# A change to a kernel

A Trainium2 kernel in raw Bass for eight cores. Each change is traced through the code before it is run; then its result is given, and at the end why.

## The inputs

From the reference program:

~~~python
D_MODEL = 1024
BATCH = 8
SEQ = 4096
DEPTH = 1
MEM_TOKENS = 256
RMS_EPS = 1e-5
D_MIX = D_MODEL
HEAD_DIM = 64
ATTN_WIDTH = D_MIX // 2
N_Q_HEADS = ATTN_WIDTH // HEAD_DIM
N_KV_HEADS = 2
Q_PER_KV = N_Q_HEADS // N_KV_HEADS
WINDOW = 128
ATTN_BLOCK = 128
ROT_DIM = HEAD_DIM // 4
ROPE_THETA = 500000.0
MAX_POS_OFFSET = 2048
SSD_WIDTH = D_MIX - ATTN_WIDTH
SSD_HEAD_DIM = 64
SSD_HEADS = SSD_WIDTH // SSD_HEAD_DIM
SSD_GROUPS = 2
SSD_HEADS_PER_GROUP = SSD_HEADS // SSD_GROUPS
SSD_STATE = 128
SSD_CONV = 4
SSD_CHUNK = 128
SSD_CONV_DIM = SSD_WIDTH + 2 * SSD_GROUPS * SSD_STATE
DT_MIN = 0.001
DT_MAX = 0.1
SPLIT_POINTS = (
    ATTN_WIDTH,
    ATTN_WIDTH + N_KV_HEADS * HEAD_DIM,
    ATTN_WIDTH + 2 * N_KV_HEADS * HEAD_DIM,
    ATTN_WIDTH + 2 * N_KV_HEADS * HEAD_DIM + SSD_WIDTH,
    ATTN_WIDTH + 2 * N_KV_HEADS * HEAD_DIM + SSD_WIDTH + SSD_CONV_DIM,
)
IN_PROJ_DIM = SPLIT_POINTS[-1] + SSD_HEADS
XATTN_HEADS = 4
XATTN_HEAD_DIM = 128
N_GROUPS = 4
~~~

The reference program's inputs, by name, type and shape, before any split over the cores:

~~~text
x: float32 [8, 4096, 1024]
mem: float32 [8, 256, 1024]
positions: int32 [8, 4096]
mix_norm_w: float32 [1, 1024]
w_in: float32 [1, 1024, 2312]
attn_sinks: float32 [1, 8]
ssd_conv_w: float32 [1, 4, 1024]
ssd_conv_b: float32 [1, 1024]
ssd_dt_bias: float32 [1, 8]
ssd_a_log: float32 [1, 8]
ssd_d: float32 [1, 8]
attn_out_norm_w: float32 [1, 512]
ssd_out_norm_w: float32 [1, 512]
w_out: float32 [1, 1024, 1024]
xattn_norm_w: float32 [1, 1024]
mem_norm_w: float32 [1, 1024]
xattn_w_q: float32 [1, 1024, 512]
xattn_w_kv: float32 [1, 1024, 1024]
xattn_w_o: float32 [1, 512, 1024]
ffn_norm_w: float32 [1, 1024]
router_group_w: float32 [1, 1024, 4]
router_group_b: float32 [1, 4]
router_expert_w: float32 [1, 1024, 32]
router_expert_b: float32 [1, 32]
expert_w_gate: float32 [1, 32, 1024, 256]
expert_w_up: float32 [1, 32, 1024, 256]
expert_w_down: float32 [1, 32, 256, 1024]
final_norm_w: float32 [1024]
~~~

## The kernel

This version passes the check below. Parts that the changes do not touch are left out, as marked.

~~~python
import numpy as np
import concourse.bass as bass
import concourse.mybir as mybir
from concourse.bass_utils import run_bass_kernel_spmd
F32 = mybir.dt.float32
BF16 = mybir.dt.bfloat16
I32 = mybir.dt.int32
AF = mybir.ActivationFunctionType
ALU = mybir.AluOpType
PI = float(np.pi)
D = 1024
NCORES = 8
SEQ = 4096
MEMT = 256
C_MIXW, C_XAW, C_MEMW, C_FFNW, C_CONVB, C_CONVW, C_INVF, C_MXN, NCOL = 0, 8, 16, 24, 32, 40, 72, 73, 81
# ... lines 16 to 18 left out
NRING = 11
OOB = 1 << 20
# ... lines 21 to 25 left out
class Sched:
    def __init__(self, nc):
        self.nc = nc
        self.eng = {"pe": nc.tensor, "act": nc.scalar, "dve": nc.vector,
                    "pool": nc.gpsimd, "sp": nc.sync}
# ... lines 31 to 48 left out
    def _model(self, e, reads, writes, dur, dma=False, occ=0.1, nb=0):
# ... lines 50 to 56 left out
        if dma:
            self.dfree = max(self.dfree, t) + nb / 190e3
            fin = max(fin, self.dfree + 2.0)
        self.efree[e] = t + occ if dma else fin
# ... lines 61 to 98 left out
    def start_of(self, it):
# ... lines 100 to 102 left out
        elif kind == "dma":
            e, reads, writes, nb = a[0], a[4], a[5], it[2].get("not_before", 0.0)
# ... lines 105 to 114 left out
    def emit(self, items):
        self.collect = None
        for (kind, a, kw) in items:
            if kind == "op":
                self.op(*a)
            elif kind == "dma":
                kw = dict(kw)
                nb = kw.pop("not_before", None)
                self.dma(*a, **kw)
# ... lines 124 to 127 left out
    def op(self, e, fn, reads=(), writes=(), cost=0.5):
# ... lines 129 to 134 left out
        waits = list(self.defer.values())
# ... lines 136 to 150 left out
    def dma(self, q, out, in_, key, reads=(), writes=(), **kw):
        if self.collect is not None:
            self.collect.append(("dma", (q, out, in_, key, reads, writes), kw))
            return
        nb = 1
        for d_ in out.shape:
            nb *= int(d_)
        nb *= 2 if out.dtype == BF16 else 4
        self._model(q, reads, writes, 2.0 + nb / 150e3, dma=True, occ=(0.65 if q == "pool" else 0.4),
                    nb=nb * (1.5 if q == "pool" else 1.0))
        dk = ("d", key)
        if dk not in self.dsem:
            self.dsem[dk] = self.nc.alloc_semaphore("d_%d" % len(self.dsem))
            self.dcnt[dk] = 0
        self._deps(q, reads, writes)
        ins = self.eng[q].dma_start(out=out, in_=in_, **kw)
        self.dcnt[dk] += 16
        ins.then_inc(self.dsem[dk], 16)
        self.vc[(dk, self.dcnt[dk])] = dict(self.waited[q])
        self._record((dk, self.dcnt[dk]), reads, writes)
    def idma(self, fn, key, reads=(), writes=()):
# ... lines 172 to 174 left out
        self._model("pool", reads, writes, 4.0, dma=True, occ=1.2)
        dk = ("d", key)
        if dk not in self.dsem:
            self.dsem[dk] = self.nc.alloc_semaphore("d_%d" % len(self.dsem))
# ... lines 179 to 191 left out
    def finish(self, q="sp"):
# ... lines 193 to 237 left out
def _build(T, chk):
    assert T % 512 == 0
    NCH = T // 128
    NST = T // 512
# ... lines 242 to 245 left out
    def din(name, shape, dt=F32):
        return nc.dram_tensor(name, list(shape), dt, kind="ExternalInput").ap()
    x_d = din("x", [T, D])
    mem_d = din("mem", [MEMT, D])
    pos_d = din("pos", [128, T // 16], I32)
    wf_d = din("wf", [14 * 128, 1024])
    wt_d = din("wt", [128, 8 * 648])
    wo_d = din("wo", [D, D])
    xq_d = din("xq", [D, 512])
    xkv_d = din("xkv", [D, 1024])
# ... lines 256 to 260 left out
    cols_d = din("cols", [128, NCOL])
# ... lines 262 to 268 left out
    wb_d = nc.dram_tensor("wbscr", [32 * 128, 6144], BF16).ap()
    tg_d = nc.dram_tensor("trigtab", [4, 8, T], F32).ap()
    sl_d = nc.dram_tensor("slots", [33 * REG, 2], I32).ap()
    _NC[0] = nc
    S = Sched(nc)
    A = Arena(nc, 207 * 1024)
    _chk = chk
    def chk(stage):
        try:
            _chk(stage)
        except Exception:
            S.finish("sp")
# ... lines 281 to 329 left out
    def ts(eng, out, in0, s1, s2, op0, op1, R, W):
        if op1 is None:
            S.op(eng, lambda e: e.tensor_scalar(out=out, in0=in0, scalar1=s1, scalar2=None, op0=op0), R, W,
                 cost=ecost(eng, out))
        else:
            S.op(eng, lambda e: e.tensor_scalar(out=out, in0=in0, scalar1=s1, scalar2=s2, op0=op0, op1=op1), R, W,
                 cost=ecost(eng, out))
# ... lines 337 to 344 left out
    def mm(lst, R, W):
        def f(e):
            first = None
            for (o, l, r, st, sp) in lst:
                i = e.matmul(o, lhsT=l, rhs=r, start=st, stop=sp)
                first = first or i
            return (first, i)
        c = sum(max(0.2, fsz(r) / 860.0) if l.dtype == F32 else max(0.09, fsz(r) / 1900.0)
                      for (o, l, r, st, sp) in lst)
        S.op("pe", f, R, W, cost=c)
    def tr(lst, idn, R, W):
        def f(e):
            first = None
            for (o, i_) in lst:
                i = e.transpose(out=o, in_=i_, identity=idn)
# ... lines 360 to 364 left out
    def memset(eng, ap, v, W):
        S.op(eng, lambda e: e.memset(ap, v), (), W)
    cols = A.alloc([NCOL], F32)
# ... lines 368 to 383 left out
    S.dma("sp", identf, ident_d, "identf", writes=["identf"])
    S.dma("sp", cols, cols_d, "cols", writes=["cols"])
    cp("dve", identb, identf, ["identf"], ["identb"])
    one_c = ones[:, 0:1]
    rotb = A.alloc([128], BF16)
    slv = sl_d.rearrange("(a p c) o -> a p (c o)", a=3, p=128)
    mball = A.alloc([4, 128], BF16)
    mbias = [mball[:, 0:2, :], mball[:, 2:4, :]]
    epsc = A.alloc([1], F32)
    nhalf = A.alloc([2], F32)
    chk(1)
    def rstd_chain(ss, rstd, inv_n, kss, krs):
        act(rstd, ss, AF.Ln, [kss, "epsc"], [krs], scale=inv_n, bias=epsc)
        act(rstd, rstd, AF.Exp, [krs], [krs], scale=-0.5)
    mark0 = A.off
    Wf = A.alloc([14, 8, 128], BF16)
    Wt = A.alloc([8, 648], BF16)
    Wo = A.alloc([8, 1024], BF16)
    def fold(W, src, st, kst, k, sc):
        n_ = fsz(W)
        S.dma("sp", st[:, 0:n_], src, "fold" + kst[0], writes=kst)
        if len(W.shape) == 2:
            ts("dve", W, st[:, 0:n_], sc, None, ALU.mult, None, kst + ["cols"], [k])
        else:
            tt("dve", W, st[:, 0:n_].rearrange("p (a b) -> p a b", a=8), sc, ALU.mult, kst + ["cols"], [k])
# ... lines 409 to 421 stand in the diff
            yield
            tt("dve", W, st[:, 0:8 * n_].rearrange("p (a b) -> p a b", a=8), mixw.to_broadcast([128, 8, n_]), ALU.mult,
               kst + ["cols"], [k])
# ... lines 425 to 442 stand in the diff
    xT = [A.alloc([8, 512], BF16) for _ in range(2)]
    COS = A.alloc([512], F32)
    SIN = A.alloc([512], F32)
    qTs = [A.alloc([4, 512], BF16) for _ in range(2)]
    kThs = [A.alloc([2, 640], BF16) for _ in range(2)]
    Vhs = [A.alloc([5, 2, 65], BF16) for _ in range(2)]
    rt1 = A.alloc([512], F32)
    rt2 = A.alloc([512], F32)
    qab = A.alloc([512], BF16)
    xpre = [A.alloc([515], F32) for _ in range(2)]
    halo = A.alloc([8, 3], F32)
    cacc = [A.alloc([512], F32) for _ in range(4)]
    xacts = [A.alloc([8, 512], BF16) for _ in range(2)]
    xsB2 = [A.alloc([768], BF16) for _ in range(2)]
    zss = [[A.alloc([512], BF16) for _ in range(4)] for _ in range(2)]
    dtts = [A.alloc([4, 8], F32) for _ in range(2)]
    das = [A.alloc([4, 8], F32) for _ in range(2)]
    edec = [A.alloc([3, 4, 8], F32) for _ in range(2)]
    dtds = [A.alloc([4, 8], F32) for _ in range(2)]
    Pb = [A.alloc([512], BF16) for _ in range(2)]
    attn = A.alloc([512], F32)
    mix = [A.alloc([1024], BF16) for _ in range(2)]
    mixT = A.alloc([8, 128], BF16)
    drhs = A.alloc([8, 128], F32)
    segc = A.alloc([8, 128], F32)
    cbm = A.alloc([2, 128], F32)
    MT = A.alloc([8, 128], BF16)
# ... lines 470 to 478 left out
    tgi = mixT.rearrange("p a b -> p (a b)").bitcast(F32)[:, 0:T // 16].bitcast(I32)
    S.dma("sp", tgi, pos_d, "posi", writes=["mixT"])
    S.dma("sp", trif, tri_d, "trif", writes=["trif"])
    S.dma("sp", rows[:, 0:R_FNW], rows_d[:, 0:R_FNW], "rows", writes=["rows"])
    xl0 = [(xin[0], "xin0"), (xin[1], "xin1"), (xrs[0], "xrs0"), (xrs[1], "xrs1")]
    for j in range(4):
        S.dma("sp", xl0[j][0], x_d[j * 128:(j + 1) * 128, :], xl0[j][1], writes=[xl0[j][1]])
    ts("dve", ntrf, trif, -1.0, 1.0, ALU.mult, ALU.add, ["trif"], ["ntrf"])
# ... lines 487 to 489 left out
    ts("dve", abc, abc, -1.0, None, ALU.mult, None, ["abc"], ["abc"])
    S.dma("sp", junk[:, 0:128], rotm_d, "junk", writes=["junk"])
    cp("dve", rotb, junk[:, 0:128], ["junk"], ["rotb"])
    ts("dve", mbias[0], trif.unsqueeze(1).to_broadcast([128, 2, 128]), -30000.0, None, ALU.mult, None,
       ["trif"], ["mbias"])
    ts("dve", mbias[1], trif.unsqueeze(1).to_broadcast([128, 2, 128]), 30000.0, -30000.0, ALU.mult, ALU.add,
# ... lines 496 to 501 left out
    Wkv = Wo
    memT = segc.rearrange("p a b -> p (a b)").bitcast(BF16).rearrange("p (a b) -> p a b", a=8)
    memx = A.view(off_y1, [1024], F32)
    memw = segc.rearrange("p a b -> p (a b)")
    memn = MT.rearrange("p a b -> p (a b)")
    KWKV, KMEMX, KMEMN, KMEMT = ["Wo"], ["y1", "y2_0"], ["MT"], ["segc0", "segc1"]
    memset("dve", Vm[:, :, :, 128:129], 1.0, ["Vm"])
    def memkv_gen():
        ssc, rsc = sm[:, 10:11], sm[:, 11:12]
        for m in range(2):
            S.dma("sp", memx, mem_d[m * 128:(m + 1) * 128, :], "memx", writes=KMEMX)
            yield
            act(junk, memx, AF.Square, KMEMX, ["junk", "mkss"], accum_out=ssc)
# ... lines 515 to 519 left out
            act(memn, memx, AF.Copy, KMEMX + ["mkrs"], KMEMN, scale=rsc)
# ... lines 521 to 526 left out
            tt("dve", memT[:, :, m * 128:(m + 1) * 128], pbb.rearrange("p (c t) -> p c t", c=8),
               cols[:, C_MEMW:C_MEMW + 8].unsqueeze(2).to_broadcast([128, 8, 128]), ALU.mult,
               [kb, "cols"], KMEMT)
            PSr(kb)
            yield
        for h in range(4):
            (pb, kb), = yield from PSa(1)
            mm([(pb[:, 0:256], Wkv[:, kc, h * 128:(h + 1) * 128], memT[:, kc, :], kc == 0, kc == 7) for kc in range(8)],
               KWKV + KMEMT, [kb])
# ... lines 536 to 539 left out
        for m in range(2):
            (pb, kb), = yield from PSa(1)
            mm([(pb, memT[:, kc, m * 128:(m + 1) * 128], Wkv[:, kc, 512:1024], kc == 0, kc == 7) for kc in range(8)],
               KWKV + KMEMT, [kb])
# ... lines 544 to 548 left out
    for q_ in range(2):
        memset("pool", Vhs[q_][:, :, :, 64:65], 1.0, ["Vh%d_%d" % (q_, c) for c in range(5)])
        memset("pool", kThs[q_], 0.0, ["kTh%d" % q_])
    def XT(s_):
        return ["xT%d_%d" % (s_ % 2, j) for j in range(4)]
    def run_streams(gens):
        live = list(gens)
        order = {id(g_): i_ for i_, g_ in enumerate(live)}
        pend = {}
        idle = 0
        while live or pend:
            moved = False
            for g_ in list(live):
                if id(g_) in pend:
                    continue
                S.collect = []
                try:
                    next(g_)
                except StopIteration:
                    live.remove(g_)
                got, S.collect = S.collect, None
                if got:
                    pend[id(g_)] = got
                    moved = True
            if pend:
                best = min(pend, key=lambda k: (round(S.start_of(pend[k][0]), 2), order[k]))
                S.emit(pend.pop(best))
                moved = True
            idle = 0 if moved else idle + 1
            assert idle < 10000, "stream scheduler stuck"
        assert not any(ps_busy), "PSUM bank leaked by a stream"
# ... lines 580 to 584 left out
    def rstd_p(ss, rstd, kss, krs):
        n_ = fsz(ss)
        ts("pool", rstd, ss, 1e-5, None, ALU.add, None, [kss], [krs])
# ... lines 588 to 590 left out
    def a1_gen(s_, j0):
        xt_ = xT[s_ % 2]
        yield from wait(("rope", s_ - 2), ("conv", s_ - 2, 0), ("conv", s_ - 2, 1), ("a3", s_ - 2))
        for j in (j0, j0 + 2):
# ... lines 595 to 599 left out
            if s_ > 0:
                S.dma("sp", xs_, x_d[n * 128:(n + 1) * 128, :], kx, writes=[kx])
# ... lines 602 to 615 left out
            FL[("a1", s_, j)] = True
    FL = {}
    def wait(*ks):
        while not all(FL.get(k) for k in ks):
            yield
    NCT = T // 16
    tgS = [t_[:, 0:NCT] for t_ in (rt1, rt2, attn, mixT.rearrange("p a b -> p (a b)").bitcast(F32))]
    def trig_all():
        KT = ["rt1", "rt2", "attn", "mixT"]
        ang, tga, tgr, out_ = tgS
        tgi = out_.bitcast(I32)
        cp("dve", ang, tgi, [KT[3]], [KT[0]])
        yield
        ts("dve", ang, ang, cols[:, C_INVF:C_INVF + 1], None, ALU.mult, None, [KT[0], "cols"], [KT[0]])
        yield
        for (rows_, shift) in (((0, 1), PI / 2), ((2, 3), 0.0)):
            ts("dve", tga, ang, shift, None, ALU.add, None, [KT[0]], [KT[1]])
            yield
            ts("dve", tgr, tga, 1.0 / (2 * PI), None, ALU.mult, None, [KT[1]], [KT[2]])
            yield
            cp("dve", tgi, tgr, [KT[2]], [KT[3]])
            yield
            cp("dve", tgr, tgi, [KT[3]], [KT[2]])
            yield
            stt("dve", tga, tgr, -2 * PI, tga, ALU.mult, ALU.add, [KT[2], KT[1]], [KT[1]])
            yield
            ts("dve", tga, tga, -PI, PI, ALU.max, ALU.min, [KT[1]], [KT[1]])
            yield
            for k in rows_:
                ov = mix[k // 2].bitcast(F32)[:, (k % 2) * 256:(k % 2) * 256 + NCT]
                ko = "mix%s%d" % ("AB"[k % 2], k // 2)
                act(ov, tga, AF.Sin, [KT[1]], [ko], scale=(-1.0 if k == 2 else 1.0))
                yield
                S.dma("sp", tg_d[k].rearrange("f (b c) -> (f b) c", b=16), ov, "tgw%d" % k, reads=[ko],
                      writes=["tg%d" % k])
                yield
        FL["trigall"] = True
    def trig_gen(s_):
        yield from wait(("rope", s_ - 1), "trigall")
        for (tab, ktab, k0) in ((COS, "COS", 0), (SIN, "SIN", 2)):
            for h in range(2):
                S.dma("sp", tab[h * 64:h * 64 + 16, :],
# ... lines 658 to 660 left out
        FL[("trig", s_)] = True
    def proj_fm(s_, c, pb, kb):
        xt_ = xT[s_ % 2]
        mm([(pb, Wf[:, c, kc, :], xt_[:, kc, :], kc == 0, kc == 7) for kc in range(8)],
           ["Wf%d" % c] + XT(s_), [kb])
        return pb, kb
    def rope_gen(s_):
        q_ = s_ % 2
        qT, kTh = qTs[q_], kThs[q_]
        kqT, kkT = "qT%d" % q_, "kTh%d" % q_
        yield from wait(("trig", s_), ("swa", s_ - 2), *[("a1", s_, j) for j in range(4)])
# ... lines 672 to 676 left out
        for (ca, outap, kout) in items:
            yield from wait(("wf", ca))
# ... lines 679 to 692 left out
        FL[("rope", s_)] = True
    def conv_gen(s_, par):
        yield from wait(("ssd", s_ - 2), *[("a1", s_, j) for j in range(4)])
        for c in range(par, 8, 2):
            hb = c // 4
            yield from wait(("silu", s_, 0) if hb else ("silu", s_ - 1, 1), ("wf", 6 + c))
# ... lines 699 to 712 left out
            ts("dve", ac, xp[:, 0:512], cols[:, C_CONVW + c * 4:C_CONVW + c * 4 + 1], None, ALU.mult, None,
               [kxp, "cols"], [kac])
            yield
            for jt in range(1, 4):
                stt("dve", ac, xp[:, jt:jt + 512], cols[:, C_CONVW + c * 4 + jt:C_CONVW + c * 4 + jt + 1], ac,
                    ALU.mult, ALU.add, [kxp, "cols", kac], [kac])
                yield
            FL[("cacc", s_, c)] = True
    def silu_gen(s_):
        q_ = s_ % 2
        xact, zs = xacts[q_], zss[q_]
        xt_ = xT[s_ % 2]
        yield from wait(("ssd", s_ - 2), "trigall", "wt", *[("a1", s_, j) for j in range(4)])
        for hb in range(2):
            yield from wait(*[("cacc", s_, hb * 4 + i) for i in range(3)])
            pz = yield from PSa(2)
            for i, j in enumerate((2 * hb, 2 * hb + 1)):
                mm([(pz[i][0], xt_[:, kc, j * 128:(j + 1) * 128], Wt[:, kc, 0:512], kc == 0, kc == 7) for kc in range(8)],
                   ["Wt", XT(s_)[j]], [pz[i][1]])
                yield
            yield from wait(*[("cacc", s_, hb * 4 + i) for i in range(4)])
            for c in range(hb * 4, hb * 4 + 4):
                act(xact[:, c, :], cacc[c % 4], AF.Silu, ["cacc%d" % (c % 4), "cols"], ["xact%d_%d" % (q_, c)],
                    bias=cols[:, C_CONVB + c:C_CONVB + c + 1])
            for i, j in enumerate((2 * hb, 2 * hb + 1)):
                act(zs[j], pz[i][0], AF.Silu, [pz[i][1]], ["zs%d_%d" % (q_, j)])
                PSr(pz[i][1])
            yield
            FL[("silu", s_, hb)] = True
        FL[("conv", s_, 0)] = FL[("conv", s_, 1)] = True
    def a3_gen(s_):
        q_ = s_ % 2
        dtt, Vh, da, dtd, ed = dtts[q_], Vhs[q_], das[q_], dtds[q_], edec[q_]
        kdt, kda, kdd, ked = "dt%d" % q_, "da%d" % q_, "dtd%d" % q_, "ed%d" % q_
        yield from wait(("swa", s_ - 2), ("ssd", s_ - 2), "wt", *[("a1", s_, j) for j in range(4)])
# ... lines 748 to 751 left out
        for j in range(4):
            tok = slice(j * 128, (j + 1) * 128)
            (p2, k2), = yield from PSa(1)
            mm([(p2[:, 0:136], xt_[:, kc, tok], Wt[:, kc, 512:648], kc == 0, kc == 7) for kc in range(8)],
               ["Wt", XT(s_)[j]], [k2])
            yield
            cp("dve", Vh[:, 1 + j, :, 0:64], p2[:, 0:128].rearrange("p (g d) -> p g d", g=2), [k2], ["Vh%d_%d" % (q_, 1 + j)])
# ... lines 759 to 778 left out
        FL[("a3", s_)] = True
    def swa_gen(s_):
        q_ = s_ % 2
        qT, kTh, Vh = qTs[q_], kThs[q_], Vhs[q_]
        kqT, kkT = "qT%d" % q_, "kTh%d" % q_
        yield from wait(("rope", s_), ("a3", s_))
        ssc, rsc = smA[:, 8:9], smA[:, 9:10]
        for j in range(4):
# ... lines 787 to 789 left out
            for g in range(2):
# ... lines 791 to 814 left out
                mm(lst, ["P0", "P1", "Vh%d_%d" % (q_, j), "Vh%d_%d" % (q_, j + 1)], [kO])
# ... lines 816 to 828 left out
            yield from wait(("op", n - 2))
            ts("dve", mix[j % 2][:, 0:512], attn, rsc, None, ALU.mult, None, ["attn", "swrs"], ["mixA%d" % (j % 2)])
            yield
            FL[("swa_c", n)] = True
        FL[("swa", s_)] = True
    def ssdF_gen(s_):
        p_ = s_ % 2
        xact, dtt, da, dtd = xacts[p_], dtts[p_], das[p_], dtds[p_]
        kd, kda, kdd = "dt%d" % p_, "da%d" % p_, "dtd%d" % p_
        XACT = ["xact%d_%d" % (p_, c) for c in range(8)]
        yield from wait(("a3", s_), "memkv")
        for j in range(4):
            n = s_ * 4 + j
            q_ = n % 2
            yield from wait(("ssdT", n - 2))
# ... lines 844 to 846 left out
            tt("pool", drhs, da[:, j, :].unsqueeze(2).to_broadcast([128, 8, 128]),
               trif.unsqueeze(1).to_broadcast([128, 8, 128]), ALU.mult, [kda, "trif"], ["drhs"])
            yield
            pR = yield from PSa(2)
            for hb in range(2):
                mm([(pR[hb][0], ntrf, drhs[:, hb * 4:(hb + 1) * 4, :].rearrange("p h l -> p (h l)"), True, True)],
                   ["ntrf", "drhs"], [pR[hb][1]])
# ... lines 854 to 859 left out
            yield from wait(("conv", s_, 0))
# ... lines 861 to 894 left out
            FL[("ssdF", n)] = True
    def ssdT_gen(s_):
        p_ = s_ % 2
        xact, zs = xacts[p_], zss[p_]
        XACT = ["xact%d_%d" % (p_, c) for c in range(8)]
        for j in range(4):
            n = s_ * 4 + j
            q_ = n % 2
            yield from wait(("ssdF", n))
# ... lines 904 to 906 left out
            ed, kec = edec[p_], "ed%d" % p_
# ... lines 908 to 930 left out
            tt("pool", y1f, y1f, zs[j], ALU.mult, ["y1", "zs%d_%d" % (p_, j)], ["y1"])
# ... lines 932 to 937 left out
            yield from wait(("op", n - 2))
            for g in range(2):
                ts("dve", mix[j % 2][:, 512 + g * 256:512 + (g + 1) * 256], y1f[:, g * 256:(g + 1) * 256],
                   smA[:, 14 + g:15 + g], None, ALU.mult, None, ["y1", "sdrs"], ["mixB%d" % (j % 2)])
                yield
            FL[("ssd_c", n)] = True
            FL[("ssdT", n)] = True
        FL[("ssd", s_)] = True
    def op_gen(s_):
        for j in range(4):
            n = s_ * 4 + j
            kx = "xrs%d" % (n % 2)
            xr = xrs[n % 2]
            S.dma("sp", xr, x_d[n * 128:(n + 1) * 128, :], kx, writes=[kx])
            yield
            yield from wait(("swa_c", n), ("ssd_c", n))
            (pb, kb), = yield from PSa(1)
            pbb = pb.bitcast(BF16)
            mx_ = mix[j % 2]
            tr([(pbb[:, c * 128:(c + 1) * 128], mx_[:, c * 128:(c + 1) * 128]) for c in range(8)], identb,
               ["mixA%d" % (j % 2), "mixB%d" % (j % 2), "identb"], [kb])
            yield
            FL[("op", n)] = True
            cp("act", mixT.rearrange("p c t -> p (c t)"), pbb, [kb], ["mixT"])
            PSr(kb)
            yield
            for hf in range(2):
                (po, ko), = yield from PSa(1)
                mm([(po, mixT[:, kc, :], Wo[:, kc, hf * 512:(hf + 1) * 512], kc == 0, kc == 7) for kc in range(8)],
                   ["mixT", "Wo"], [ko])
                yield
                tt("dve", xr[:, hf * 512:(hf + 1) * 512], po, xr[:, hf * 512:(hf + 1) * 512], ALU.add,
                   [ko, kx], [kx])
                PSr(ko)
                yield
            S.dma("sp", x2_d[n * 128:(n + 1) * 128, :], xr, kx, reads=[kx], writes=["x2d%d" % n])
            yield
# ... lines 975 to 982 stand in the diff
                t_ += CASTP
                yield
    for k_ in ("swa", "ssd", "op", "ssdT", "rope"):
        FL[(k_, -1)] = True
        FL[(k_, -2)] = True
    for (tab, ktab, v_) in ((COS, "COS", 1.0), (SIN, "SIN", 0.0)):
# ... lines 989 to 1014 stand in the diff
    S.fence(A_keys)
    WR_off = A.off
    WR = A.alloc([NRING, 6144], BF16)
    endring = A.off
    iot = A.alloc([NIOT], F32)
    trisb = A.alloc([128], BF16)
    onesb = A.alloc([128], BF16)
    posf4 = [A.alloc([4], F32) for _ in range(2)]
    fl4 = A.alloc([4], F32)
    cumf = A.alloc([32], F32)
    cumb = A.alloc([32], BF16)
    smB = A.alloc([32], F32)
    rstdm = A.alloc([NCH], F32)
    markM = A.off
    NPRE = 5
    A.off = mark0 + NPRE * 12288
    fnr = A.alloc([1024], F32)
    yacc = A.alloc([8, 1024], F32)
    Wxq = A.alloc([8, 512], BF16)
    Wxo = A.alloc([4, 1024], BF16)
    Wr32 = A.alloc([8, 36], F32)
    x2nT = A.alloc([8, 512], BF16)
    assert A.off <= endring
# ... lines 1038 to 1044 left out
    x3T32 = A.alloc([8, 512], F32)
    lgT = A.alloc([512], F32)
    lg4 = A.alloc([4, 36], F32)
    rs = A.alloc([4, 12], F32)
    r44 = [A.alloc([4, 4], F32) for _ in range(4)]
    r432 = [A.alloc([4, 32], F32) for _ in range(5)]
    ohsb = A.alloc([4, 32], BF16)
    posi = A.alloc([8], I32)
    prt = A.alloc([8, 2], I32)
    prtf = prt.rearrange("p a b -> p (a b)").bitcast(F32).rearrange("p (a b) -> p a b", b=2)
    S.dma("sp", x3T32, xq_d.rearrange("(c p) n -> p c n", p=128), "Wxq", writes=["x3T"])
    S.dma("pool", Wxo, xo_d.rearrange("(c p) n -> p c n", p=128), "Wxo", writes=["Wxo"])
    S.dma("sp", iot, iot_d, "iot", writes=["iot"])
    S.dma("sp", fnr, fnr_d, "fnr", writes=["fnr"])
    S.dma("sp", Wr32, wr_d.rearrange("(c p) n -> p c n", p=128), "Wr32", writes=["Wr32"])
    for q_ in range(4):
        tt("dve", Wxq[:, 2 * q_:2 * q_ + 2, :], x3T32[:, 2 * q_:2 * q_ + 2, :],
           cols[:, C_XAW + 2 * q_:C_XAW + 2 * q_ + 2].unsqueeze(2).to_broadcast([128, 2, 512]), ALU.mult,
           ["x3T", "cols"], ["Wxq"])
    tt("dve", Wr32, Wr32, cols[:, C_FFNW:C_FFNW + 8].unsqueeze(2).to_broadcast([128, 8, 36]), ALU.mult,
       ["Wr32", "cols"], ["Wr32"])
    cp("dve", trisb, iot[:, I_TRI:I_TRI + 128], ["iot"], ["trisb"])
    cp("dve", onesb, ones, ["ones"], ["onesb"])
    memset("dve", cumf, 0.0, ["cumf"])
    memset("dve", cumb, 0.0, ["cumb"])
    NSTP = NCH // 4
    def load_w(e_, sl):
        S.dma("sp", WR[:, sl, :], wb_d[e_ * 128:(e_ + 1) * 128, :], "Wp%d" % e_, reads=["wb%d" % e_], writes=["Wp%d" % e_])
    FB = {}
    def waitb(*ks):
        while not all(FB.get(k) for k in ks):
            yield
    def la_gen(par):
        ssc, rsc = smB[:, par * 2:par * 2 + 1], smB[:, par * 2 + 1:par * 2 + 2]
        kss, krs, kxn = "lass%d" % par, "lars%d" % par, "x2n%d" % par
        for s_ in range(NSTP):
            yield from waitb(("xo", s_ - 2, 0), ("xo", s_ - 2, 1))
            for j in (par, par + 2):
                ci = s_ * 4 + j
                ky = "y%d" % (ci % 8)
                ya = yacc[:, ci % 8, :]
                S.dma("sp", ya, x2_d[ci * 128:(ci + 1) * 128, :], ky, reads=["x2d%d" % ci], writes=[ky])
                yield
                act(junk, ya, AF.Square, [ky], ["junk", kss], accum_out=ssc)
                yield
                yield from rstd_g(ssc, rsc, 1.0 / D, kss, krs)
                act(x2n[par], ya, AF.Copy, [ky, krs], [kxn], scale=rsc)
                yield
                yield from waitb(("qx", s_ - 1))
                (pb, kb), = yield from PSa(1)
                pbb = pb.bitcast(BF16)
                tr([(pbb[:, c * 128:(c + 1) * 128], x2n[par][:, c * 128:(c + 1) * 128]) for c in range(8)], identb,
                   [kxn, "identb"], [kb])
                yield
                cp("dve", x2nT[:, :, j * 128:(j + 1) * 128], pbb.rearrange("p (c t) -> p c t", c=8), [kb], ["x2nT%d" % j])
# ... lines 1100 to 1103 left out
    def xa_gen():
        for s_ in range(NSTP):
            yield from waitb(("la", s_, 0), ("la", s_, 1))
            for h in range(4):
                (pb, kb), = yield from PSa(1)
                mm([(pb, Wxq[:, kc, h * 128:(h + 1) * 128], x2nT[:, kc, :], kc == 0, kc == 7) for kc in range(8)],
# ... lines 1110 to 1117 left out
            for h in range(4):
# ... lines 1119 to 1135 left out
                tt("dve", oT[:, h, :], pO, rden[h % 2], ALU.mult, [kO, "rden%d" % (h % 2)], ["oT%d_%d" % (s_ % 2, h)])
# ... lines 1137 to 1139 left out
    def xo_gen(par):
        ssc = smB[:, 12 + par:13 + par]
        kss = "xoss%d" % par
        for s_ in range(NSTP):
            yield from waitb(("xa", s_), ("rt", s_ - 2))
            oT = oTs[s_ % 2]
            KOT = ["oT%d_%d" % (s_ % 2, h) for h in range(4)]
            for j in (par, par + 2):
# ... lines 1148 to 1151 left out
                for hf in range(2):
                    (po, ko), = yield from PSa(1)
                    mm([(po, oT[:, kc, j * 128:(j + 1) * 128], Wxo[:, kc, hf * 512:(hf + 1) * 512], kc == 0, kc == 3)
                        for kc in range(4)], KOT + ["Wxo"], [ko])
# ... lines 1156 to 1160 left out
                S.dma("sp", out_d[ci * 128:(ci + 1) * 128, :], ya, "x3s%d" % (ci % 8), reads=[ky], writes=["x3d%d" % ci])
# ... lines 1162 to 1167 left out
                S.dma("sp", xn_d[ci * 128:(ci + 1) * 128, :], x3n[par], kx3, reads=[kx3], writes=["xnd%d" % ci])
# ... lines 1169 to 1187 left out
    def rt_gen():
# ... lines 1189 to 1193 left out
        for s_ in range(NSTP):
# ... lines 1195 to 1198 left out
            mm([(pl[0:36, :], Wr32[:, kc, :], x3T32[:, kc, :], kc == 0, kc == 7) for kc in range(8)],
# ... lines 1200 to 1231 left out
            ts("dve", pen, oh4, 1e30, -1e30, ALU.mult, ALU.add, ["oh4"], ["pen"])
# ... lines 1233 to 1240 left out
            for (m_, c_, oh_, km, kc, ko) in ((m1, c1, oh1, "m1", "c1", "oh1"), (m2, c2, oh2, "m2", "c2", "oh2")):
# ... lines 1242 to 1247 left out
                red(c_, tmp, ALU.min, ["tmp"], [kc])
                yield
                tt("dve", oh_, iEM, bc_in(c_, 32), ALU.is_equal, ["iot", kc], [ko])
# ... lines 1251 to 1274 left out
            ts("dve", dn, df, 1.0, None, ALU.add, None, ["df"], ["dn"])
            yield
            recip(dn, dn, ["dn"], ["dn"])
            yield
            tt("dve", fl4, c1, c2, ALU.is_gt, ["c1", "c2"], ["fl4"])
            yield
            stt("dve", prt[:, 0:4, 0], fl4, 8192.0, iot[:, I_TOK + s_ * 4:I_TOK + s_ * 4 + 4], ALU.mult, ALU.add,
                ["fl4", "iot"], ["prt0"])
            yield
            stt("dve", prt[:, 4:8, 0], fl4, -8192.0, iot[:, I_TOK2 + s_ * 4:I_TOK2 + s_ * 4 + 4], ALU.mult, ALU.add,
                ["fl4", "iot"], ["prt1"])
            yield
            tt("dve", prtf[:, 0:4, 1], dn, gg, ALU.mult, ["dn", "gg"], ["prt0"])
            yield
            tt("dve", prtf[:, 4:8, 1], gg, prtf[:, 0:4, 1], ALU.subtract, ["gg", "prt0"], ["prt1"])
            yield
            for i, (oh_, ko) in enumerate(((oh1, "oh1"), (oh2, "oh2"))):
                tt("dve", tmp, oh_, posf, ALU.mult, [ko, "posf"], ["tmp"])
                yield
                red(posf4[i], tmp, ALU.add, ["tmp"], ["pos%d" % i])
                yield
                cp("dve", posi[:, i * 4:(i + 1) * 4], posf4[i], ["pos%d" % i], ["posi%d" % i])
                yield
                for j in range(4):
                    q_ = i * 4 + j
# ... lines 1300 to 1306 stand in the diff
            tt("dve", cumf, cumf, tmp[:, 0, :], ALU.add, ["cumf", "tmp"], ["cumf"])
            yield
            cp("dve", cumb, cumf, ["cumf"], ["cumb"])
            yield
            FB[("rt", s_)] = True
    for q_ in (-1, -2):
        FB[("xo", q_, 0)] = True
        FB[("xo", q_, 1)] = True
        FB[("rt", q_)] = True
        FB[("qx", q_)] = True
        FB[("lgm", q_)] = True
    def pre_gen():
        t_ = max(S.efree.values()) + 40.0
        for e_ in range(NPRE):
            for q_ in range(3):
                cs = slice(q_ * 2048, (q_ + 1) * 2048)
                S.dma("sp", WR[:, e_, cs], wb_d[e_ * 128:(e_ + 1) * 128, cs], "Wp%d" % e_, reads=["wb%d" % e_],
                      writes=["Wp%d" % e_], not_before=t_)
                t_ += 18.0
                yield
    run_streams([la_gen(0), la_gen(1), xa_gen(), xo_gen(0), xo_gen(1), rt_gen(), pre_gen()])
    chk(11)
    A.off = markM
    S.fence([k for k in S.last_w.keys() if not k.startswith("Wp")])
    cnt = A.alloc([32], F32)
    nt_ = A.alloc([32], F32)
    tca = [A.alloc([32], F32) for _ in range(2)]
    tc_ = A.alloc([16], F32)
    prm = A.alloc([4], F32)
    pri = A.alloc([128], I32)
    gi = A.alloc([1], I32)
    off_w = A.off
    wsel = A.alloc([1024], F32)
    spr = A.view(off_w, [128, 2], I32)
    sprf = spr.rearrange("p a b -> p (a b)").bitcast(F32).rearrange("p (a b) -> p a b", b=2)
    vf = A.view(off_w + 1024, [2, 128], F32)
    itok = A.alloc([96], I32)
    fl = A.alloc([96], F32)
    omf = A.alloc([96], F32)
    wt_ = A.alloc([96], F32)
    xg = [A.alloc([1024], BF16) for _ in range(4)] + [A.view(off_km + i * 2048, [1024], BF16) for i in range(NXG - 4)]
    xgT = [A.alloc([8, 128], BF16) for _ in range(2)] + [A.view(off_rows + i * 2048, [8, 128], BF16) for i in range(NXT - 2)]
    sg = [A.alloc([256], F32) for _ in range(2)]
    hb_ = [A.alloc([256], BF16) for _ in range(2)]
# ... lines 1351 to 1376 left out
    ts("dve", g32, cur, iop, None, ALU.is_le, None, [kcur, "iot"], ["cmp"])
# ... lines 1378 to 1382 left out
    SLK = ["sl%d" % q_ for q_ in range(8)]
# ... lines 1384 to 1387 left out
    ts("dve", ge1, eid, NRING - 0.5, None, ALU.is_ge, None, ["eid"], ["ge1"])
    ts("dve", ge2, eid, 2 * NRING - 0.5, None, ALU.is_ge, None, ["eid"], ["ge2"])
    tt("dve", s12, ge1, ge2, ALU.add, ["ge1", "ge2"], ["s12"])
    stt("dve", s12, s12, -float(NRING), eid, ALU.mult, ALU.add, ["s12", "eid"], ["s12"])
    memset("dve", prm[:, 0:1], 0.0, ["prm"])
    ts("dve", prm[:, 1:2], s12, 6144.0, 6144.0 * (NRING - 1), ALU.mult, ALU.min, ["s12"], ["prm"])
    ts("dve", lt32, eid, 31.5, None, ALU.is_lt, None, ["eid"], ["lt32"])
    tt("dve", lt32, lt32, ge1, ALU.mult, ["lt32", "ge1"], ["lt32"])
    ts("dve", w_, kk, 0.0, None, ALU.is_equal, None, ["kk"], ["w_"])
    tt("dve", prm[:, 2:3], w_, lt32, ALU.mult, ["w_", "lt32"], ["prm"])
    ts("dve", prm[:, 3:4], eid, 31.0, 128.0, ALU.min, ALU.mult, ["eid"], ["prm"])
# ... lines 1399 to 1405 left out
    ts("dve", fl, pv[:, 0:96], 8191.5, None, ALU.is_ge, None, [kv_], ["fl"])
    stt("dve", itok, fl, -8192.0, pv[:, 0:96], ALU.mult, ALU.add, ["fl", kv_], ["itok"])
    cp("dve", wt_, pv[:, 96:192], [kv_], ["wt_"])
    ts("dve", omf, fl, -1.0, 1.0, ALU.mult, ALU.add, ["fl"], ["omf"])
# ... lines 1410 to 1412 left out
        S._deps(e, ["pri"], [])
        return nc.values_load(pri[row:row + 1, t:t + 1], engines=[EN[e]], min_val=0, max_val=mx,
                              skip_runtime_bounds_check_because="the table is computed from counts that bound it")
    EN = {"pe": mybir.EngineType.PE, "sp": mybir.EngineType.SP}
    WRf = WR.rearrange("p r n -> p (r n)")
    XND = ["xnd%d" % c for c in range(NCH)]
    X3D = ["x3d%d" % c for c in range(NCH)]
    def rfree(e, i0):
        S.eng[e].get_value_cache().barrier()
        for i in range(i0, nc.next_id()):
            for nm in ("%s_tmp_%d" % (e.upper(), i), "%s_tmp_load_arena_%d" % (e.upper(), i)):
                try:
                    nc.lookup_reg(nm)
                except ValueError:
                    continue
                if nm not in keep:
                    S.eng[e].free_register(bass.RegisterHandle(nm, EN[e]))
    keep = set()
    bnd = nc.gpsimd.alloc_register("bnd")
    nc.gpsimd.reg_mov(bnd, T - 1)
    def wcond(u):
        i0 = nc.next_id()
        c = vload("sp", 2, u, 1)
        so = vload("sp", 1, u, (NRING - 1) * 6144)
        wr = vload("sp", 3, u, 31 * 128)
        S.dma("sp", WRf[:, bass.ds(so, 6144)], wb_d[bass.ds(wr, 128), :], "Wc%d" % (u % NRING),
              reads=["wb%d" % e_ for e_ in range(32)], writes=["Wc%d" % (u % NRING)], cond=c)
        rfree("sp", i0)
    def gather(t):
        S.idma(lambda e: e.indirect_dma_start(
            out=xg[t % NXG], out_offset=None, in_=xn_d,
            in_offset=bass.IndirectOffsetOnAxis(ap=itok[:, t:t + 1], axis=0),
            bounds_check=bnd, oob_is_err=False), "xg%d" % (t % NXG), reads=["itok"] + XND, writes=["xg%d" % (t % NXG)])
    def ZK(t):
        return ["zb%d_0" % (t % 4), "zb%d_1" % (t % 4)]
    def zgather(t):
        S.idma(lambda e: e.indirect_dma_start(
            out=zb[t % 4][:, 0:1024], out_offset=None, in_=out_d,
            in_offset=bass.IndirectOffsetOnAxis(ap=itok[:, t:t + 1], axis=0),
            bounds_check=bnd, oob_is_err=False), "zg%d" % (t % 4),
            reads=["itok"] + X3D + ["zs%d" % u for u in range(0, t - 3)], writes=ZK(t))
    def zscat(t):
        S.idma(lambda e: e.indirect_dma_start(
            out=out_d, out_offset=bass.IndirectOffsetOnAxis(ap=itok[:, t:t + 1], axis=0),
            in_=ot[t % 3], in_offset=None, bounds_check=bnd, oob_is_err=False), "zs%d" % (t % 3),
            reads=["itok", "ot%d" % (t % 3)], writes=["zs%d" % t])
    def bank(i):
        return pst[:, i * 512:(i + 1) * 512], "ps%d" % i
    def tT(t):
        pb, kb = bank(t % 2)
        pbb = pb.bitcast(BF16)
        tr([(pbb[:, c * 128:(c + 1) * 128], xg[t % NXG][:, c * 128:(c + 1) * 128]) for c in range(8)], identb,
           ["xg%d" % (t % NXG), "identb"], [kb])
    def tTe(t):
        pb, kb = bank(t % 2)
        cp("act", xgT[t % NXT].rearrange("p c t -> p (c t)"), pb.bitcast(BF16), [kb], ["xgT%d" % (t % NXT)])
    SO = {}
    def wkeys(t):
        return ["Wc%d" % (t % NRING)] + (["Wp%d" % t] if t < NRING else [])
    def gU(t):
        pb, kb = bank(2 + t % 2)
        i0 = nc.next_id()
        SO[t] = vload("pe", 1, t, (NRING - 1) * 6144)
        keep.clear()
        keep.add(SO[t].val.handles[0].name)
        mm([(pb, xgT[t % NXT][:, kc, :], WRf[:, bass.ds(SO[t] + kc * 512, 512)], kc == 0, kc == 7) for kc in range(8)],
           ["xgT%d" % (t % NXT)] + wkeys(t), [kb])
        rfree("pe", i0)
    def hid(t):
        pb, kb = bank(2 + t % 2)
        act(sg[t % 2], pb[:, 0:256], AF.Silu, [kb], ["sg%d" % (t % 2)])
        tt("dve", hb_[t % 2], sg[t % 2], pb[:, 256:512], ALU.mult, ["sg%d" % (t % 2), kb], ["h%d" % (t % 2)])
    def hTr(t):
        pb, kb = bank(4)
        pbb = pb.bitcast(BF16)
        tr([(pbb[:, c * 128:(c + 1) * 128], hb_[t % 2][:, c * 128:(c + 1) * 128]) for c in range(2)], identb,
           ["h%d" % (t % 2), "identb"], [kb])
        cp("act", hT[t % 2].rearrange("p c t -> p (c t)"), pbb[:, 0:256], [kb], ["hT%d" % (t % 2)])
    dn_i = [0]
    def dN(t):
        so = SO.pop(t)
        i0 = nc.next_id()
        for hf in range(2):
            pb, kb = bank(5 + dn_i[0] % 3)
            dn_i[0] += 1
            kz = "zb%d_%d" % (t % 4, hf)
# ... lines 1499 to 1511 left out
    def fin2(t):
        ss = smB[:, 16 + t % 4:17 + t % 4]
        kss = "fss%d" % (t % 4)
        ts("dve", wsel, fnw, fl[:, t:t + 1], omf[:, t:t + 1], ALU.mult, ALU.add, ["fl", "omf", "rows2"],
           ["wsel"] + (["spr", "vf0", "vf1"] if t == 0 else []))
        ts("dve", ss, ss, fl[:, t:t + 1], omf[:, t:t + 1], ALU.mult, ALU.add, [kss, "fl", "omf"], [kss])
# ... lines 1518 to 1527 left out
    for t in range(NT + 2):
        if t < NT:
            if NPRE + t < NRING:
                load_w(NPRE + t, NPRE + t)
            if t >= 1 and t + NRING - 1 < NT:
                wcond(t + NRING - 1)
# ... lines 1534 to 1553 left out
    S.finish("sp")
    return nc
def _prep_shared(inp):
# ... lines 1557 to 1574 left out
    wf = np.concatenate([q, kd[0], kd[1], xbc], axis=1)
    rotm = np.zeros((128, 128), f32)
    for m_ in range(128):
        d_ = m_ % 64
        k_ = m_ + 8 if d_ < 8 else (m_ - 8 if d_ < 16 else m_)
        rotm[k_, m_] = 1.0
    wt = np.ascontiguousarray(np.concatenate([z, v, dt], axis=1))
    assert wf.shape == (D, 1792) and wt.shape == (D, 648)
    wf = np.ascontiguousarray(wf.reshape(8, 128, 14, 128).transpose(2, 1, 0, 3).reshape(14 * 128, 1024))
    wtz = wt[:, 0:512].reshape(8, 128, 4, 128).transpose(1, 2, 0, 3).reshape(128, 4096)
    wtv = wt[:, 512:640].reshape(8, 128, 128).transpose(1, 0, 2).reshape(128, 1024)
    wtd = wt[:, 640:648].reshape(8, 128, 8).transpose(1, 0, 2).reshape(128, 64)
    wt = np.ascontiguousarray(np.concatenate([wtz, wtv, wtd], axis=1))
    def colv(vv):
        return np.asarray(vv, f32).reshape(8, 128).T
    cols = np.zeros((128, NCOL), f32)
    cols[:, C_MIXW:C_MIXW + 8] = colv(inp["mix_norm_w"][0])
    cols[:, C_XAW:C_XAW + 8] = colv(inp["xattn_norm_w"][0])
    cols[:, C_MEMW:C_MEMW + 8] = colv(inp["mem_norm_w"][0])
    cols[:, C_FFNW:C_FFNW + 8] = colv(inp["ffn_norm_w"][0])
    cols[:, C_CONVB:C_CONVB + 8] = colv(inp["ssd_conv_b"][0])
    cw = np.asarray(inp["ssd_conv_w"], f32)[0]
    for c in range(8):
        for j in range(4):
            cols[:, C_CONVW + c * 4 + j] = cw[j, c * 128:(c + 1) * 128]
    inv = (np.float32(500000.0) ** (-np.arange(0, 16, 2, dtype=np.float32) / np.float32(16))).astype(f32)
    invf = np.repeat(inv, 16)
    cols[:, C_INVF] = invf
    cols[:, C_MXN:C_MXN + 8] = colv(np.concatenate([np.asarray(inp["attn_out_norm_w"], f32)[0],
# ... lines 1604 to 1632 left out
    return {
        "wf": wf, "wt": wt, "wo": np.ascontiguousarray(np.asarray(inp["w_out"], f32)[0]),
# ... lines 1635 to 1640 left out
        "cols": cols, "rows": rows,
# ... lines 1642 to 1657 left out
~~~

## The check

Each version is built for the chip and then run in the instruction-level simulator with its race detector on. The run must end, and the outputs must be finite and agree with the reference within bounds. A version can fail by a data race, a semaphore race, a deadlock, NaN or inf, wrong values, a read of memory that it has not written, or a refusal by the build. The simulator fills memory that was never written with NaN and refuses most reads of bytes that still belong to an earlier tile.

## Change 1, to the kernel above

~~~diff
--- before.py
+++ after.py
@@ -409,13 +409,13 @@
     def fold_gen(f):
         xv = xacts[1].rearrange("p a b -> p (a b)").bitcast(F32)
         mixw = cols[:, C_MIXW:C_MIXW + 8].unsqueeze(2)
-        NFS = 5
+        NFS = 3
         jf = {c: (Wf[:, c], wf_d[c * 128:(c + 1) * 128, :], "Wf%d" % c, 128, ("wf", c)) for c in range(14)}
         jt = {c: (Wt[:, :, c * 128:(c + 1) * 128], wt_d[:, c * 1024:(c + 1) * 1024], "Wt", 128, ("wt", c)) for c in range(5)}
         jt[5] = (Wt[:, :, 640:648], wt_d[:, 5120:5184], "Wt", 8, ("wt", 5))
         jobs = [jf[c] for c in JORD[0]] + [jt[c] for c in JORD[1]] + [jf[c] for c in JORD[2]]
         stg = [(xv[:, 0:1024], ["xact1_%d" % c for c in range(4)]), (xv[:, 1024:2048], ["xact1_%d" % c for c in range(4, 8)]),
-               (drhs.rearrange("p a b -> p (a b)"), ["drhs"]), (memw, KMEMT), (memx, KMEMX)]
+               (drhs.rearrange("p a b -> p (a b)"), ["drhs"])]
         st, kst = stg[f]
         for (W, src, k, n_, flag) in jobs[f::NFS]:
             S.dma("sp", st[:, 0:8 * n_], src, "fold%d" % f, writes=kst)
@@ -425,18 +425,13 @@
             yield
             FL[flag] = True
     def post_gen():
-        yield from wait(*[("wf", c) for c in range(14)], *[("wt", c) for c in range(6)])
+        S.dma("pool", Wkv, xkv_d.rearrange("(c p) n -> p c n", p=128), "Wkv", writes=KWKV, not_before=20.0)
+        yield
+        FL["wkv"] = True
+        yield from wait(*[("wt", c) for c in range(6)])
         FL["wt"] = True
         S.dma("sp", rows[:, R_FNW:NROW], rows_d[:, R_FNW:NROW], "rows2", writes=["rows2"])
         yield
-        S.dma("pool", Wkv, xkv_d.rearrange("(c p) n -> p c n", p=128), "Wkv", writes=KWKV)
-        yield
-        memset("dve", drhs.rearrange("p a b -> p (a b)").bitcast(I32)[:, 0:726], OOB, ["drhs"])
-        for i in range(3):
-            S.dma("sp", slv[i], drhs.rearrange("p a b -> p (a b)").bitcast(I32)[:, 0:726], "slots", reads=["drhs"],
-                  writes=["slots"])
-        yield
-        FL["wkv"] = True
     xin = [A.alloc([1024], F32) for _ in range(2)]
     xrs = [A.alloc([1024], F32) for _ in range(2)]
     xn = [A.alloc([1024], BF16) for _ in range(2)]
@@ -975,8 +970,8 @@
     def cast_gen():
         yield from wait(("rope", 0))
         t_ = max(S.efree.values())
-        for e_ in range(32):
-            for q_ in range(3):
+        for i_ in range(96):
+                e_, q_ = i_ // 12 * 4 + i_ % 4, i_ // 4 % 3
                 cs = slice(q_ * 2048, (q_ + 1) * 2048)
                 S.dma("pool", wb_d[e_ * 128:(e_ + 1) * 128, cs], we_d[e_ * 128:(e_ + 1) * 128, cs],
                       "wb%d" % e_, writes=["wb%d" % e_], not_before=t_)
@@ -989,26 +984,36 @@
         memset("pool", tab, v_, [ktab])
     for k_ in (("silu", -1, 1), ("conv", -1, 0), ("conv", -1, 1), ("conv", -2, 0), ("conv", -2, 1), ("a3", -1), ("a3", -2)):
         FL[k_] = True
+    def slot_gen():
+        yield from wait(("ssd", NST - 1))
+        memset("pool", drhs.rearrange("p a b -> p (a b)").bitcast(I32)[:, 0:726], OOB, ["drhs"])
+        yield
+        for i in range(3):
+            S.dma("sp", slv[i], drhs.rearrange("p a b -> p (a b)").bitcast(I32)[:, 0:726], "slots", reads=["drhs"],
+                  writes=["slots%d" % i])
+            yield
     def chain(f, *a):
         for s_ in range(NST):
             yield from f(s_, *a)
-    def wo_gen():
+    def wo_gen(p_):
         yield from wait("memkv")
-        for kc in range(8):
-            fold(Wo[:, kc, :], wo_d[kc * 128:(kc + 1) * 128, :], xrs[kc % 2], ["xrs%d" % (kc % 2)], "Wo",
-                 cols[:, C_MXN + kc:C_MXN + kc + 1])
-            yield
-        FL["wo"] = True
+        for kc in range(p_, 8, 2):
+            S.dma("sp", xrs[p_], wo_d[kc * 128:(kc + 1) * 128, :], "foldo%d" % p_, writes=["xrs%d" % p_])
+            yield
+            ts("dve", Wo[:, kc, :], xrs[p_], cols[:, C_MXN + kc:C_MXN + kc + 1], None, ALU.mult, None,
+               ["xrs%d" % p_, "cols"], ["Wo"])
+            yield
+        FL[("wo", p_)] = True
     def ops_gen():
-        yield from wait("wo")
+        yield from wait(("wo", 0), ("wo", 1))
         yield from chain(op_gen)
     def mem_gen():
         yield from wait("wkv")
         yield from memkv_gen()
         FL["memkv"] = True
-    run_streams([trig_all(), ops_gen(), chain(ssdT_gen), chain(ssdF_gen), chain(swa_gen), cast_gen(), chain(a3_gen), chain(rope_gen),
+    run_streams([trig_all(), post_gen(), fold_gen(0), fold_gen(1), fold_gen(2), mem_gen(), wo_gen(0), wo_gen(1), ops_gen(), chain(ssdT_gen), chain(ssdF_gen), chain(swa_gen), cast_gen(), chain(a3_gen), chain(rope_gen),
                  chain(conv_gen, 0), chain(conv_gen, 1), chain(silu_gen), chain(a1_gen, 0), chain(a1_gen, 1),
-                 fold_gen(0), fold_gen(1), fold_gen(2), fold_gen(3), fold_gen(4), post_gen(), wo_gen(), mem_gen(), chain(trig_gen)])
+                 chain(trig_gen), slot_gen()])
     chk(9)
     A_keys = list(S.last_w.keys())
     A.off = mark0
@@ -1300,7 +1305,7 @@
                     S.idma(lambda e: e.indirect_dma_start(
                         out=sl_d, out_offset=bass.IndirectOffsetOnAxis(ap=posi[:, q_:q_ + 1], axis=0),
                         in_=prt[:, q_, :], in_offset=None), "sl%d" % q_,
-                        reads=["posi%d" % i, "prt%d" % i, "slots"], writes=["sl%d" % q_])
+                        reads=["posi%d" % i, "prt%d" % i, "slots0", "slots1", "slots2"], writes=["sl%d" % q_])
                     yield
             red(tmp[:, 0, :], ohsb.rearrange("p j e -> p e j"), ALU.add, ["ohsb"], ["tmp"])
             yield
~~~

### Trace

1. The hunks, in order.
 - fold_gen: `NFS` 5→3; staging through `memw` and `memx` is dropped, leaving two halves of `xacts[1]` and `drhs`.
 - post_gen: the `Wkv` DMA moves first with `not_before=20.0`; the wait for the 14 `("wf", c)` flags goes; the slot fill goes.
 - cast_gen: the 96 DMAs are reordered.
 - slot_gen: a pool memset of `drhs`, then three DMAs to `slv[i]` under keys `slots0..2` on one semaphore key `"slots"`.
 - wo_gen: split in two, staging in `xrs[p_]`, flags `("wo", p_)`; ops_gen waits for both.
 - run_streams: new order, three fold streams, slot_gen.
 - The slot scatters read `slots0..2`.

2. fold_gen. `jobs[f::3]` over 14+6 = 20 jobs gives f=0: 0,3,…,18 (7), f=1: 1,…,19 (7), f=2: 2,…,17 (6). Every job is covered once, `stg[f]` has three entries, and each flag follows its `tt`. A 128-column job stages 8·128 = 1024 fp32, which is the size of `drhs` and of each half of `xv` (8·512 bf16 = 2048 fp32). Sizes close.

3. Does early memkv collide with fold staging? memkv writes `y1`, `y2_0`, `MT` and `segc0/1`, among others, and reads `Wo`. No fold stream stages there now, so dropping `(memw, KMEMT), (memx, KMEMX)` is what permits the overlap. ssdF waits `"memkv"` and ssdT waits `("ssdF", n)`, so segc, MT and y1 are not taken by the scan early. Closed for those two streams.

4. Flags of post_gen. The first collected item is the pool DMA; after it is emitted `FL["wkv"]` is set, so mem_gen's reads of `Wkv` are emitted after its writer and carry the key `Wo`. `emit` pops `not_before`, so `dma_start` never sees it. The DMA casts fp32 to bf16 from gpsimd, the queue the Trainium skill's DMA page requires for a cast. `"wt"` waits for all six `("wt", c)`, and a3 and silu read `Wt` behind it. Readers of Wf, rope and conv, each wait `("wf", …)` for their own tile. No flag is left without a setter.

5. The removed wf wait also kept `drhs` apart: a3 needed `"wt"`, which needed every fold, and ssdF waits for a3. Now ssdF waits for `("a3", s_), "memkv"` (and `("ssdT", n - 2)`, preset for the first two chunks), then pool writes `drhs`; its `("conv", s_, 0)` wait comes after. Fold stream 2 stages jobs 2,5,8,11,14,17 in `drhs`; any of these in `JORD[2]` follow the Wt jobs. Can fold's DMA and its `tt` straddle ssdF's write? Key tracking orders each access against the other in emission order, so no race would appear, but the contents would be wrong. Nothing printed forbids it except modelled time. JORD's contents are left out.

6. The time, roughly, from `_model`: a 512 KiB load occupies the shared DMA clock about 2.8 µs, and 19 large folds about 52 µs. The Wkv load, 4 MiB at 1.5 weight, adds about 33 µs. Folds may therefore end around 90 to 105 µs with the first x loads. On the other side Wkv lands near 55 µs. Then mem tile 0 loads behind it, goes through square, rstd, copy, transpose and multiply, tile 1 repeats this through the same `memx`, and 48 matmuls with evacuations follow: about 85 to 95 µs. a3(0) needs all Wt jobs and then four rounds of matmul and small operations. Stream 2's last job is number 17 of 0..19, so it is done a little before the folds end. The two times lie close; the printed lines do not settle it. Where start times tie, fold streams are listed before ssdF and win, which favours them in finishing but would also let a later fold DMA into `drhs` ahead of the matmul that reads it. This stays open as the main danger, with finite wrong values as its form.

7. `xacts[1]` staging in streams 0 and 1. Its first other writer is silu(1), which needs `cacc` of superstep 1, hence conv(0) of both parities complete, hence wf 6..13 folded. Only wf 0..5 could still be pending then, and eight channels of convolution on dve come between. Nothing printed locks it, but the distance is large.

8. wo_gen. `xrs0` and `xrs1` hold x tiles 2 and 3 for a1 at s_=0, loaded before the streams. wo_gen overwrites them only after `"memkv"`; a1(0) needs only those tiles, xT and a bank, so its reads should be emitted long before. For p_=0 the kc are 0,2,4,6, for p_=1 they are 1,3,5,7: all eight. Each DMA writes `xrs%d` and waits for the previous `ts` by key. `Wo` was Wkv; memkv's matmuls are recorded as readers of `Wo`, and the dve writes follow them. op_gen reads `xrs` for its residual only after both flags. Closed by `yield from wait(("wo", 0), ("wo", 1))`.

9. cast_gen. i_=0..3 gives e_=0..3 with q_=0; i_=4 gives e_=0, q_=1; i_=12 gives e_=4, q_=0; i_=95 gives e_=28+3=31, q_=2. All 32·3 pairs occur once, each expert in q order. The three DMAs of one expert share key `wb%d` as semaphore and as write, so each waits for its predecessor.

10. slot_gen. It waits `("ssd", NST - 1)`, after the last ssdF and its matmuls on `drhs`, so the memset orders behind them by key. Memset of int32 on gpsimd in SBUF is legal. The three DMAs read 726 int32 of 1024, as before, and slot_gen is in the list, so all of `sl_d` is initialised before the scatters.

11. The three slot DMAs now have different write keys, so they can be in flight together on semaphore `"slots"` with thresholds 16, 32, 48. The Trainium skill's DMA page warns that wait ≥16 can then be filled by another DMA's increments. Does anyone wait for less than 48? The scatter reads all three keys, and the fence takes A_keys, so each consumer of the bytes needs 48, which only all three can fill. Whether `_deps` also emits the smaller waits is in left-out lines; `self.defer.values()` suggests one entry per semaphore. No printed consumer relies on 16 alone.

12. PSUM and deadlock. silu holds two banks while waiting for its fourth `cacc`; that needs a conv bank and a fold, and folds take no bank. memkv takes one bank at a time. No cycle is visible.

13. Weighing. The places that could fail are `drhs` between fold stream 2 and ssdF (wrong values, dependent on modelled time and JORD) and the shared slots semaphore (a semaphore race, only if smaller waits are emitted). Neither is certain. The riskiest access is ssdF's `tt("pool", drhs, …)`; the line that most holds it back is `yield from wait(("a3", s_), "memkv")`, whose two branches are long. The forecast leans narrowly to a pass, with wrong values as the alternative.

Verdict before the run: it passes the check (chance of passing: 57 in 100).

### Result

The version passed the check. It also gave the right result on a Trainium2 chip.

## Why change 1 passed

A near version failed with a semaphore race:

~~~text
SemaphoreRace: SP (I-8200) waits for semaphore $129 d_24 >= 16, which can be met by Pool (I-783) (incremented it to 16) and also by Pool (I-907) (incremented it to 48): on hardware the wait may pass after either.
~~~

From that version to this one:

~~~diff
--- before.py
+++ after.py
@@ -971,9 +971,9 @@
         yield from wait(("rope", 0))
         t_ = max(S.efree.values())
-        for e_ in range(32):
-            for q_ in range(3):
+        for i_ in range(96):
+                e_, q_ = i_ // 12 * 4 + i_ % 4, i_ // 4 % 3
                 cs = slice(q_ * 2048, (q_ + 1) * 2048)
                 S.dma("pool", wb_d[e_ * 128:(e_ + 1) * 128, cs], we_d[e_ * 128:(e_ + 1) * 128, cs],
-                      "wb%d" % e_, writes=["wb%d_%d" % (e_, q_)], not_before=t_)
+                      "wb%d" % e_, writes=["wb%d" % e_], not_before=t_)
                 t_ += CASTP
                 yield
@@ -1075,5 +1075,5 @@
     NSTP = NCH // 4
     def load_w(e_, sl):
-        S.dma("sp", WR[:, sl, :], wb_d[e_ * 128:(e_ + 1) * 128, :], "Wp%d" % e_, reads=["wb%d_2" % e_], writes=["Wp%d_2" % e_])
+        S.dma("sp", WR[:, sl, :], wb_d[e_ * 128:(e_ + 1) * 128, :], "Wp%d" % e_, reads=["wb%d" % e_], writes=["Wp%d" % e_])
     FB = {}
     def waitb(*ks):
@@ -1326,6 +1326,6 @@
             for q_ in range(3):
                 cs = slice(q_ * 2048, (q_ + 1) * 2048)
-                S.dma("sp", WR[:, e_, cs], wb_d[e_ * 128:(e_ + 1) * 128, cs], "Wp%d" % e_, reads=["wb%d_2" % e_],
-                      writes=["Wp%d_%d" % (e_, q_)], not_before=t_)
+                S.dma("sp", WR[:, e_, cs], wb_d[e_ * 128:(e_ + 1) * 128, cs], "Wp%d" % e_, reads=["wb%d" % e_],
+                      writes=["Wp%d" % e_], not_before=t_)
                 t_ += 18.0
                 yield
@@ -1442,5 +1442,5 @@
         wr = vload("sp", 3, u, 31 * 128)
         S.dma("sp", WRf[:, bass.ds(so, 6144)], wb_d[bass.ds(wr, 128), :], "Wc%d" % (u % NRING),
-              reads=["wb%d_2" % e_ for e_ in range(32)], writes=["Wc%d" % (u % NRING)], cond=c)
+              reads=["wb%d" % e_ for e_ in range(32)], writes=["Wc%d" % (u % NRING)], cond=c)
         rfree("sp", i0)
     def gather(t):
@@ -1474,5 +1474,5 @@
     SO = {}
     def wkeys(t):
-        return ["Wc%d" % (t % NRING)] + (["Wp%d_2" % t] if t < NRING else [])
+        return ["Wc%d" % (t % NRING)] + (["Wp%d" % t] if t < NRING else [])
     def gU(t):
         pb, kb = bank(2 + t % 2)
~~~

The place most exposed is `cast_gen`. Its three DMAs for an expert share the semaphore key `"wb%d" % e_`, reaching 16, 32 and 48. In the passing version all three also declare `writes=["wb%d" % e_]`, so by write-after-write each should wait for the one before (the lines of `_deps` are left out), and a later reader of the key needs the last count, 48. The count 16 can then only mean that the first landed.

The near version declared `writes=["wb%d_%d" % (e_, q_)]`. Nothing then ordered the three DMAs, and increments of a later one could fill a wait meant for the first. The message shows that: an SP wait for `d_24 >= 16` can be met by Pool I-783 (to 16) or Pool I-907 (to 48). `d_24` is one expert's `wb` semaphore: semaphores are numbered by first use, the 32 of `wb` come before those of the later Pool gathers and scatters, and the only Pool DMAs that differ are these, three to a semaphore. The lines that issue the SP wait are not printed; among the printed calls only the fences take the key of part 0, while a read of `wb%d_2`, as in `load_w`, would ask for 48.

The rule comes from the message, and the skill's DMA page agrees: DMAs in flight on one semaphore can satisfy a wait early. The order `i_ // 12 * 4 + i_ % 4` puts three other experts' casts between two parts of one expert; that this hides the added wait is likely, not run. The kernel before the change has the shared key with the old order and passes, so the key, not the order, removes the fault.

The trace in hindsight. Step 9 decided it: all 96 pairs once, and "each waits for its predecessor" through the shared write key. Step 6 has a false figure: "4 MiB at 1.5 weight, adds about 33 µs". `dma` counts the bf16 `out`, so 2 MiB, weighted about 3.1 MB, or about 16.6 µs at `190e3`. The later estimates built on it shift too. Steps 5, 6 and 7 rest on modelled time, with `JORD` left out; step 8 rests on left-out `a1_gen` lines; step 11 guesses at `_deps`. For the tested inputs the result settles the doubts over `drhs`, `xacts[1]` and `xrs`, and shows no smaller, ambiguous wait reported on `"slots"`; why none arises is not printed. Step 13 named `drhs` as riskiest, while the near run points to `cast_gen`.

To carry over. When a change reorders or renames the write keys of DMAs that share one semaphore, check that each still waits for its predecessor, or is ordered after every wait that does not count it, or that every wait on it asks for the full total.
